# A change to a kernel

A Trainium2 kernel in raw Bass. Each change is traced through the code before it is run; then its result is given, and at the end why.

## The inputs

From the reference program:

~~~python
D_MODEL = 1024
BATCH = 1
SEQ = 256
DEPTH = 1
GRID_W = 64
CTX_LEN = 256
D_MIX = D_MODEL
D_FOURIER = D_MIX // 4
FOURIER_GROUPS = 4
D_FG = D_FOURIER // FOURIER_GROUPS
HEAD_DIM = 64
NA_HEADS = (D_MIX // 2) // HEAD_DIM
D_NA = NA_HEADS * HEAD_DIM
D_CONV = D_MIX - D_FOURIER - D_NA
CONV_WIDTH = 3
D_IN_PROJ = D_FOURIER + 3 * D_NA + 3 * D_CONV
NA_KH = 8
NA_KW = 16
NA_QB = 16
NA_KB = 32
N_GROUPS = 4
EXPERTS_PER_GROUP = 8
N_EXPERTS = N_GROUPS * EXPERTS_PER_GROUP
TOP_K = 2
D_EXPERT = 512
EPS = 1e-6
NEG_INF = -1e30
DEPTH_2 = 4
N_HEADS = D_MODEL // HEAD_DIM
SWA_KV_HEADS = max(1, N_HEADS // 8)
N_MIXERS = 3
SB_BLOCK = 128
MOBA_BLOCK = 256
MOBA_TOPK = 3
MOBA_QCHUNK = 16
SWA_WINDOW = 128
ROPE_THETA = 10000.0
D_FF = -(-8 * D_MODEL // (3 * 256)) * 256
_drawn_inputs = setup_inputs
def setup_inputs(seed=0):
    out = dict(first_inputs(seed))
    for name, value in second_inputs(seed + 1).items():
        if name != "x":
            out[name + "_2"] = value
    return out
def setup_inputs(seed=0):
    import zlib
    import numpy as np
    out = dict(_drawn_inputs(seed))
    spreads = {}
    factors = {'norm2': 2.68,
     'rpb': 8.0,
     'b_rg': 8.0,
     'b_re': 5.396,
     'norm_gain_2': 4.065,
     'moba_qk_gain_2': 8.0,
     'swa_qk_gain_2': 8.0,
     'swa_sinks_2': 200.0}
    for name, (base, spread) in spreads.items():
        noise = np.random.default_rng([zlib.crc32(name.encode()), seed]).standard_normal(out[name].shape)
        drawn = base * np.exp(spread * noise) if base else spread * noise
        out[name] = __import__('jax').numpy.asarray(drawn.astype(out[name].dtype))
    for name, factor in factors.items():
        out[name] = (out[name] * factor).astype(out[name].dtype)
    return out
~~~

## The kernel

This version passes the check below. Parts that the changes do not touch are left out, as marked.

~~~python
from contextlib import ExitStack
import numpy as np
import concourse.bass as bass
from concourse import mybir
F32 = mybir.dt.float32
F32R = mybir.dt.float32r
ALU = mybir.AluOpType
ACT = mybir.ActivationFunctionType
AX = mybir.AxisListType
P = 128
D = 1024
KT = D // P
T = 256
TT = T // P
HD = 64
# ... lines 16 to 21 left out
PAIRS = D // (2 * HD)
# ... lines 23 to 29 left out
MODS = 6 * KT
RING = 3
SLOT = 4096
# ... lines 33 to 36 left out
KINDS = ("sb", "moba", "swa", "sb")
# ... lines 38 to 62 left out
FIRST = {}
_at = 0
for _name, _n, _ in PHASES:
    FIRST[_name] = _at
    _at += _n
def build(nc, ins, out, subs=2 + 2 * LAYERS):
# ... lines 69 to 71 left out
    with ctx:
        offset = {}
        def sb(name, shape):
# ... lines 75 to 78 left out
        def sem(name):
            return ctx.enter_context(nc.semaphore(name))
        const = sb("const_sb", [P, N_CONST])
        vec = sb("vec_sb", [P, N_VEC])
        ring = [sb(f"ring{s}", [P, SLOT]) for s in range(RING)]
        ada_ring = [sb(f"ada_ring{s}", [P, SLOT]) for s in range(3)]
        ada_rows = sb("ada_rows", [P, N_HEAD, T])
        xT = sb("xT", [P, KT, T])
        xsq = sb("xsq", [P, KT, T])
        xn = sb("xn", [P, KT, T])
        hT = sb("hT", [P, KT, T])
        rinv = sb("rinv", [P, T])
        mixT = sb("mixT", [P, KT, T])
        work = sb("work", [P, 3, 4 * 2 * T])
        gact = [sb(f"gact{s}", [P, 2, T]) for s in range(RING)]
        mod = sb("mod", [P, MODS])
        modc = sb("modc", [P, 2 * KT])
        gain = sb("gain", [P, 3, KT])
        c_wide = sb("c_wide", [P, KT, 32])
        c2_wide = sb("c2_wide", [P, KT, 32])
        qk = sb("qk", [P, 2 * T])
        qn = sb("qn", [P, 2 * T])
        qr = sb("qr", [P, 2 * T])
        vv = sb("vv", [P, 4, P])
        stat = sb("stat", [P, 8, 4])
        wf = sb("wf", [P, 2, T])
        wr = sb("wr", [P, KT, G + E])
        logit = sb("logit", [P, TT, G + E])
        small = sb("small", [P, 16, TT])
        comb = sb("comb", [P, TT, E])
        combT = sb("combT", [E, T])
        comb_e = sb("comb_e", [E, T])
        most = sb("most", [P, 1])
        win = ctx.enter_context(nc.sbuf_tensor("win", [P, 1], mybir.dt.int32))
        bank = [ctx.enter_context(nc.psum_tensor(f"bank{i}", [P, 512], F32)) for i in range(8)]
# ... lines 114 to 124 left out
        def split_views(ring, xsq, xn, hT, mixT, work, qk, qn, qr, vv):
            v = {"xsq": xsq, "hT": hT}
            v["whi"] = [(mixT if f < 2 else xn)[:, 4 * (f % 2):4 * (f % 2) + 4, :].rearrange("p a (b n) -> p (a b) n", n=P) for f in range(4)]
            v["whd"] = [b[:, 0:P * (hi - lo)] for b, lo, hi in zip(
                (flat(mixT)[:, 0:4 * T], flat(mixT)[:, 4 * T:], flat(vv), flat(work)[:, FT * T:]), parts, parts[1:])]
            v["hid_hi"] = [b[:, :].rearrange("p (t n) -> p t n", t=2) for b in (qk, qn, qr)] + [
# ... lines 131 to 136 stand in the diff
        part = split_views([as_parts(f"ring{s}", [P, SLOT]) for s in range(RING)],
                           *(as_parts(n, [P, KT, T]) for n in ("xsq", "xn", "hT", "mixT")), as_parts("work", [P, 3, 4 * 2 * T]),
                           *(as_parts(n, [P, 2 * T]) for n in ("qk", "qn", "qr")), as_parts("vv", [P, 4, P]))
        hid = full["hid"]
        mix_hi = nc.alloc_sbuf_tensor_at("mix_hi", [P, KT, T], F32R, offset=offset["work"] + 4 * 4096)
        mix_lo = nc.alloc_sbuf_tensor_at("mix_lo", [P, KT, T], F32R, offset=offset["mixT"])
# ... lines 143 to 148 stand in the diff
        pick = flat(mixT)[:, 0:TT * PACK * CAP].rearrange("p (t n) -> p t n", t=TT)
        spread = flat(mixT)[:, T:2 * T].rearrange("p (t n) -> p t n", t=TT)
        spreadT = flat(mixT)[:, 2 * T:3 * T]
        ye = flat(mixT)[:, 3 * T:4 * T]
# ... lines 153 to 165 left out
        landed = [sem(f"landed{s}") for s in range(RING)]
        used = [sem(f"used{s}") for s in range(RING)]
        loaded, const_loaded, rest_loaded, ctx_loaded, x_loaded, bias_loaded, side_loaded, head_loaded, head_used = (
            sem(n) for n in ("loaded", "const_loaded", "rest_loaded", "ctx_loaded", "x_loaded", "bias_loaded", "side_loaded", "head_loaded", "head_used"))
        ada_landed = [sem(f"ada_landed{s}") for s in range(3)]
        ada_used, ada_taken, mods_taken = sem("ada_used"), sem("ada_taken"), sem("mods_taken")
        rows_ready, ada_cols = sem("rows_ready"), sem("ada_cols")
        silu_done, mods_done, mods_step, mods_ready = (sem(n) for n in ("silu_done", "mods_done", "mods_step", "mods_ready"))
        sq_ready, ssq_done, ln_ms, rinv_ready, xn_ready, h_ready = (
            sem(n) for n in ("sq_ready", "ssq_done", "ln_ms", "rinv_ready", "xn_ready", "h_ready"))
        y_done, x_done = sem("y_done"), sem("x_done")
        bias_masked = sem("bias_masked")
        mix_proj, mix_act, mix_dve, dft_pe, dft_act = (sem(n) for n in ("mix_proj", "mix_act", "mix_dve", "dft_pe", "dft_act"))
        na = {n: sem("na_" + n) for n in (
            "qk_proj", "qk_ready", "v_ready", "scores", "s_ready", "mx", "m_ready", "e_ready", "rs", "p_ready",
            "t_done", "pt_act", "pt_dve", "o_done", "o_ready", "ada_row", "ada_done", "ada_ready")}
        sk = {n: sem("sb_" + n) for n in (
            "qk_proj", "qk_ready", "v_ready", "scores", "zm_ready", "abs", "exp", "ln", "sp_ready", "suffix",
            "w_ready", "a_ready", "o_done", "o_ready")}
        sf = {n: sem("sf_" + n) for n in (
            "qk_proj", "raw", "ssum", "ln", "rinv", "qn_ready", "rope", "rot", "qr_ready", "v_ready", "scores",
            "s_ready", "mx", "m_ready", "sink_in", "e_ready", "rs", "p_ready", "t_done", "pt_act", "pt_dve",
            "o_done", "o_ready")}
        sw = {n: sem("sw_" + n) for n in ("k_proj", "squared", "sin_ready", "k_ready")}
        route_done, route_act, route_step, hot_ready, top_ready, sel_ready, ranked, win_ready = (
            sem(n) for n in ("route_done", "route_act", "route_step", "hot_ready", "top_ready", "sel_ready", "ranked", "win_ready"))
        tok_turned, tok_act, tok_dve, zeroed, y_sum = (sem(n) for n in ("tok_turned", "tok_act", "tok_dve", "zeroed", "y_sum"))
        comb_turned, comb_ready, comb_sel, comb_bc, moe_gu, moe_silu, moe_mul, moe_hid = (
            sem(n) for n in ("comb_turned", "comb_ready", "comb_sel", "comb_bc", "moe_gu", "moe_silu", "moe_mul", "moe_hid"))
# ... lines 195 to 201 stand in the diff
        stored = sem("stored")
        block = ctx.enter_context(nc.Block())
        def slot(n):
            return ring[n % RING]
        def split_count(i, step, down=False):
            return (GU + KT) * i + (GU if down else 0) + step
        def wait_chunk(eng, n, r=0):
            eng.wait_ge(landed[n % RING], 16 * (n // RING + 1) + 16 * r)
        def wait_used(eng, n, r=0):
            eng.wait_ge(used[n % RING], n // RING + 1 + r)
# ... lines 212 to 223 left out
        def moe_branches(eng, expert, packed, before=None):
# ... lines 225 to 240 left out
        def group(j):
            return j * 2 // PAIRS
        GROUP = 3
        GROUPS = {"attn": ((6, 0), (6, T), (7, 0), (7, T)), "pairs": ((0, 0), (0, T), (2, 0), (2, T)),
                  "ffn": ((6, 0), (6, T), (7, 0), (7, T)), "down": ((4, 0), (4, T), (0, 0), (0, T)),
                  "norm2": ((1, 0), (1, T), (2, 0), (2, T)), "final": ((0, 0), (0, T), (1, 0), (1, T))}
        def group_bank(place, c):
            b, at = GROUPS[place][c]
            return bank[b][:, at:at + T] if c < GROUP else bank[b][:, at:at + 4 * GROUP]
        def ada_slot(m):
# ... lines 251 to 256 stand in the diff
        @block.sync
        def _(sp):
            sp.dma_start(vec[:, :], ins["vec"]).then_inc(loaded, 16)
            const_first, const_rest = const[:, 0:N_FIRST], const[:, N_FIRST:]
            between = [((const_first, ins["const"][:, 0:N_FIRST], const_loaded), (xT[:, :, :], ins["xT"], x_loaded)),
# ... lines 262 to 265 left out
            for name, count, width in phases:
                n0 = FIRST[name]
# ... lines 268 to 284 left out
            sp.dma_start(out, xT[:, :, :]).then_inc(stored, 16)
            sp.wait_ge(stored, 16)
        @block.gpsimd
        def _(pool):
# ... lines 289 to 292 left out
            for m in range(12 * LAYERS):
                if m == 0:
                    pool.wait_ge(head_used, 1)
                if m == 1:
                    wait_used(pool, FIRST["out_0"] - RING)
# ... lines 298 to 303 left out
        def _(pe):
            mm = nc.tensor.matmul
            def norm(e):
                b = norm_bank(e)
                for k in range(KT):
                    pe.wait_ge(sq_ready, KT * e + k + 1)
                    m = mm(b[:, 0:T], cst("ones"), xsq[:, k, :], start=k == 0, stop=k == KT - 1)
                m.then_inc(ssq_done, 1)
            def project(dst, w, lo, h, ready=None):
                for k in range(KT):
                    if ready is not None:
                        pe.wait_ge(h_ready, ready + k + 1)
                    m = mm(dst, w[:, k, lo:lo + P], h[:, k, :], start=k == 0, stop=k == KT - 1)
                return m
            def rows(dst, w, lo, n, h, t0=0, t1=TT):
                for t in range(t0, t1):
                    for k in range(KT):
                        m = mm(dst[:, t, :], h[:, k, t * P:(t + 1) * P], w[:, k, lo:lo + n], start=k == 0, stop=k == KT - 1)
                return m
            def split_product(dst, w, x, start, stop):
                for a, b in ((0, 0), (0, 1), (1, 0)):
                    m = mm(dst, w[a], x[b], start=start and (a, b) == (0, 0), stop=stop and a == 1)
                return m
            def chunk3(n, cols):
                return slot(n)[:, 0:KT * cols].rearrange("p (k n) -> p k n", k=KT)
            def out_proj(i):
                g = 4 * i + 3
                for c in range(2):
                    n = FIRST[f"out_{i + 1}"] + c
                    if c == 1:
                        group_columns(g, "pairs")
# ... lines 335 to 341 stand in the diff
                            m = split_product(bank[(4 + 4 * c + f) % 8][:, 0:T], (w_out_hi[f][:, k, :], part["w_gu"](n, f)[:, k, :]),
                                              (mix_hi[:, k, :], mix_lo[:, k, :]), k == 0, k == KT - 1)
                        m.then_inc(y_done if f < 3 else used[n % RING], 1)
            MIX_TILES = ((0, 0), (0, T), (2, 0), (2, T), (1, 0), (1, T), (6, 0), (7, 0))
            MIX_ORDER = (0, 1, 6, 7, 2, 3, 4, 5)
            def mix_out(d, k0, k1):
                n = FIRST["out_0"] + d // 4
# ... lines 349 to 351 left out
                for k in MIX_ORDER[k0:k1]:
                    m = mm(bank[b][:, at:at + T], chunk3(n, 512)[:, k, d % 4 * P:(d % 4 + 1) * P], mixT[:, k, :],
# ... lines 354 to 370 left out
            def ada(n, dst, r=0):
                wait_chunk(pe, n, r)
                four_tiles(dst, c_wide, chunk3(n, 512)).then_inc(used[n % RING], 1)
# ... lines 374 to 391 left out
            norm(0)
            ada(2, bank[6][:, 0:T])
            pe.wait_ge(ln_ms, 1)
            norm(1)
# ... lines 396 to 404 left out
            rows(bank[0][:, :].rearrange("p (t n) -> p t n", t=TT), chunk3(n, 512), 0, T, hT).then_inc(mix_proj, 1)
            project(bank[1][:, 0:T], chunk3(n, 512), 256, hT)
            project(bank[1][:, T:2 * T], chunk3(n, 512), 384, hT).then_inc(used[n % RING], 1)
# ... lines 408 to 411 left out
            project(bank[2][:, T:2 * T], chunk3(n, 512), 128, hT).then_inc(mix_proj, 1)
            pe.wait_ge(rinv_ready, 2)
            project(bank[3][:, 0:T], chunk3(n, 512), 256, hT)
            project(bank[3][:, T:2 * T], chunk3(n, 512), 384, hT).then_inc(used[n % RING], 1)
# ... lines 416 to 437 left out
            def na_pair(j, first, last):
                s = slot(n0)
                r = j
                if not last:
# ... lines 442 to 447 left out
                    project(bank[2][:, 0:T], w, P, hcT).then_inc(na["qk_proj"], 1)
# ... lines 449 to 452 left out
                    rows(v4[:, 2:4, :], w, 2 * P, P, hcT).then_inc(used[n0 % RING], 1)
# ... lines 454 to 496 left out
            for d in range(6):
                m = mix_out(d, KT - 1, KT)
                if d % 2:
                    m.then_inc(used[FIRST["out_0"] % RING] if d == 3 else y_done, 1)
            for d in range(6, KT):
                mix_out(d, 0, KT).then_inc(used[(FIRST["out_0"] + 1) % RING] if d == 7 else y_done, 1)
            if subs > 1:
# ... lines 504 to 506 left out
                rows(bank[0][:, 0:TT * (G + E)].rearrange("p (t n) -> p t n", t=TT), wr, 0, G + E, hT).then_inc(route_done, 1)
# ... lines 508 to 544 left out
                def gate_up_half(e, h, c):
# ... lines 546 to 551 left out
                    m.then_inc(used[(n0 + c) % RING], 1)
                def pack(p, first=False, last=False):
                    for h in range(PACK):
# ... lines 555 to 576 left out
                        m.then_inc(used[(n0 + 2) % RING], 1)
# ... lines 578 to 582 left out
                def expert(e):
# ... lines 584 to 587 left out
                    for f in range(FT_E):
                        if f == 3:
                            pe.wait_ge(moe_hid, 4 * e + 1)
                        for half in range(2):
                            for k in range(KT):
                                at = f * T + half * P
                                m = mm(bank[f % 3][:, half * T:(half + 1) * T], half_gu(k // 4)[:, k % 4, at:at + P], hT[:, k, :],
                                       start=k == 0, stop=k == KT - 1)
                                if (f, half, k) == (FT_E - 1, 1, 3):
                                    m.then_inc(used[n0 % RING], 1)
                        m.then_inc(moe_gu if f < FT_E - 1 else used[(n0 + 1) % RING], 1)
# ... lines 599 to 605 left out
                    m.then_inc(used[(n0 + 2) % RING], 1)
# ... lines 607 to 612 left out
                group_rows(1, "final")
                norm(3)
                group_columns(1, "final")
            for i in layers:
# ... lines 617 to 633 stand in the diff
                        pe.wait_ge(sk["sp_ready"], j)
                        for h in range(2):
                            sp_ = soft_l[:, 2 + h, :]
                            mm(bank[6 + h][:, 0:T], cst("suffix"), sp_[:, 0:T], start=True, stop=False, skip_group_check=True)
                            mm(bank[6 + h][:, P:T], cst("ones"), sp_[:, T:TRI], start=False, stop=True, skip_group_check=True)
                            m = mm(bank[6 + h][:, T:TRI], cst("suffix"), sp_[:, T:TRI], start=True, stop=True, skip_group_check=True)
# ... lines 640 to 646 stand in the diff
                        for h in range(2):
                            m = values(bank[3], h, range(TT), tri, probT_l)
                        m.then_inc(sk["o_done"], 1)
                    if not last:
                        pe.wait_ge(sk["qk_ready"], j + 1)
# ... lines 652 to 655 left out
                        m.then_inc(sk["scores"], 1)
                def sf_pair(step, r, first=False, last=False):
                    j = step + RING * r + base
                    n = n0 + step
                    if not last:
                        wait_chunk(pe, n, r)
                        w = chunk3(n, 3 * P)
                        project(bank[0][:, 0:T], w, 0, hT, x0 if first else None)
# ... lines 664 to 672 left out
                    if not last:
                        project(bank[0][:, T:2 * T], w, P, hT).then_inc(sf["qk_proj"], 1)
                        pe.wait_ge(sf["v_ready"], j)
                        v2 = bank[1][:, 0:T].rearrange("p (t n) -> p t n", t=TT)
                        rows(v2, w, 2 * P, P, hT, 0, 1)
                        pe.wait_ge(sf["raw"], 2 * j + 2)
                        mm(bank[2][:, :], cst("headones"), xsq[:, 0:2, :], start=True, stop=True).then_inc(sf["ssum"], 1)
                        rows(v2, w, 2 * P, P, hT, 1, 2).then_inc(used[n % RING], 1)
# ... lines 681 to 696 left out
                def swa_keys():
                    n = FIRST["kv"]
                    wait_chunk(pe, n)
                    w = chunk3(n, 3 * P)
                    project(bank[0][:, 0:T], w, 0, hT, x0)
                    project(bank[0][:, T:2 * T], w, P, hT).then_inc(sw["k_proj"], 1)
                    rows(bank[1][:, 0:T].rearrange("p (t n) -> p t n", t=TT), w, 2 * P, P, hT).then_inc(used[n % RING], 1)
                    pe.wait_ge(sw["squared"], 1)
                    mm(bank[2][:, :], cst("headones"), xsq[:, 0:2, :], start=True, stop=True).then_inc(sf["ssum"], 1)
                def swa_query(j, k0, k1):
# ... lines 707 to 712 left out
                    if k1 == KT:
                        m.then_inc(used[n % RING] if j % 4 == 3 else sf["qk_proj"], 1)
                def swa_square_sum(j):
                    pe.wait_ge(sw["squared"], j + 2)
                    mm(bank[2][:, 0:T], cst("headones"), xsq[:, 0, :], start=True, stop=True).then_inc(sf["ssum"], 1)
# ... lines 718 to 744 left out
                def swa():
# ... lines 746 to 755 left out
                    for j in range(1, PAIRS + 2):
                        if j < PAIRS:
                            swa_query(j, 0, KT // 2)
                        if j <= PAIRS:
                            swa_rotate(j - 1)
                        if j < PAIRS:
                            swa_query(j, KT // 2, KT)
                        if j <= PAIRS:
                            swa_scores(j - 1)
                        if j == PAIRS + 1:
# ... lines 766 to 768 left out
                        if j < PAIRS:
# ... lines 770 to 772 left out
                if KINDS[i] == "swa":
                    swa()
                    pe.wait_ge(o_low, PAIRS * (i + 1) - 1)
                else:
                    pair = sb_pair if KINDS[i] == "sb" else sf_pair
# ... lines 778 to 780 left out
                    steps(pe, 1, PAIRS, pair)
                    pair(PAIRS, 0, last=True)
                    pe.wait_ge(o_low, PAIRS * (i + 1) - 1)
# ... lines 784 to 786 left out
                norm(5 + 2 * i)
                if i + 1 in layers:
                    group_rows(4 * i + 4, "ffn")
                n0 = FIRST[f"gu_{i}"]
                def gate_up(step, r):
                    n = n0 + step
                    s = step % RING
                    if step >= RING:
                        pe.wait_ge(ffn_hid, GU * i + step - (RING - 1) + RING * r)
                    for f in range(4):
# ... lines 797 to 803 stand in the diff
                        m.then_inc(tile_done if f < 3 else used[n % RING], 1)
                for step in range(RING):
                    gate_up(step, 0)
                    if step == 0 and i + 1 in layers:
                        group_columns(4 * i + 4, "ffn")
# ... lines 809 to 813 left out
                n1 = FIRST[f"down_{i}"]
                def down(step, r):
# ... lines 816 to 819 left out
                    for f in range(4):
                        pe.wait_ge(w_lo, 4 * split_count(i, step, True) + f + 1 + 4 * RING * r)
                        for k in range(parts[f], parts[f + 1]):
# ... lines 823 to 825 left out
                            m = split_product(b[:, 0:T], (part["whd"][f][:, at:at + P], part["w_down"](n, f)[:, at:at + P]),
                                              (part["hid_hi"][k // 2][:, k % 2, :], part["hid"][:, k, :]), k == 0, k == FT - 1)
                        m.then_inc(tile_done if f < 3 else used[n % RING], 1)
# ... lines 829 to 834 left out
        def _(act):
            A = nc.scalar.activation
            def copy(o, i):
                return nc.scalar.copy(o, i)
# ... lines 839 to 842 left out
            def norm(e, src, ready, out_t, g, shift, between=None, high=None):
                for k in range(KT):
                    if ready:
                        act.wait_ge(ready[0], ready[1] + (k + 1) * ready[2])
                    A(xsq[:, k, :], src[:, k, :], ACT.Square).then_inc(sq_ready, 1)
                if between:
                    between()
                act.wait_ge(ssq_done, e + 1)
                A(lnms, norm_bank(e)[:, 0:T], ACT.Ln, scale=1.0 / D, bias=cst("eps")).then_inc(ln_ms, 1)
                act.wait_ge(ln_ms, e + 1)
                A(rinv[:, :], lnms, ACT.Exp, scale=-0.5).then_inc(rinv_ready, 1)
                for k in range(KT):
                    act.wait_ge(xn_ready, KT * e + k + 1)
                    if high is not None:
                        A(part["xsq"][:, k, :], xn[:, k, :], ACT.Identity, bias=shift(k)).then_inc(h_hi, 1)
                    else:
                        A(out_t[:, k, :], xn[:, k, :], ACT.Identity, scale=g(k), bias=shift(k)).then_inc(h_ready, 1)
# ... lines 860 to 869 left out
            def gcol(i):
                return lambda k: gain[:, i, k:k + 1]
            def scol(t, lo):
                return lambda k: t[:, lo + k:lo + k + 1]
            for e, src, src_loaded in ((0, xT, x_loaded), (1, ctxT, ctx_loaded)):
# ... lines 875 to 879 left out
                for k in range(KT):
                    A(xsq[:, k, :], src[:, k, :], ACT.Square).then_inc(sq_ready, 1)
# ... lines 882 to 891 left out
            copy(qr[:, :], bank[0][:, :]).then_inc(dft_act, 1)
            act.wait_ge(mix_proj, 2)
            copy(gact[0][:, :, :], bank[2][:, :].rearrange("p (t n) -> p t n", t=2)).then_inc(mix_act, 1)
            act.wait_ge(dft_pe, 1)
            copy(soft[:, 0, :], bank[4][:, :])
            copy(soft[:, 1, :], bank[5][:, :]).then_inc(dft_act, 1)
            act.wait_ge(dft_pe, 2)
            copy(prob[:, 0, 0:T], bank[6][:, 0:T])
            copy(prob[:, 1, 0:T], bank[7][:, 0:T]).then_inc(dft_act, 1)
            act.wait_ge(dft_pe, 3)
            copy(mixT[:, 0, :], bank[4][:, 0:T])
            copy(mixT[:, 1, :], bank[5][:, 0:T]).then_inc(dft_act, 1)
            def na_pair(j, first, last):
# ... lines 905 to 909 left out
                if not last:
                    act.wait_ge(na["qk_proj"], j + 1)
                    copy(qk[:, :], bank[0][:, :])
                    copy(qn[:, 0:T], bank[2][:, 0:T]).then_inc(na["qk_ready"], 1)
                if not first:
                    act.wait_ge(na["t_done"], j)
                    for q in range(2):
                        m = copy(probT[:, 0, :].rearrange("p (k q n) -> p k q n", k=4, q=2)[:, :, q, :],
# ... lines 918 to 920 left out
                    copy(mixT[:, 1 + j, :], bank[3][:, 0:T]).then_inc(na["o_ready"], 1)
# ... lines 922 to 925 left out
            if subs > 1:
                act.wait_ge(mods_ready, 2)
                norm(2, xT, (x_done, 0, 1), hT, gcol(2), scol(mod, 3 * KT))
# ... lines 929 to 934 left out
                for b in range(2):
                    m = copy(htok[:, 0, b * 512:(b + 1) * 512], bank[4 + b][:, :])
                m.then_inc(tok_act, 1)
                n0 = FIRST["moe"]
                def pack(p, first=False, last=False):
                    for h in range(PACK):
# ... lines 941 to 944 left out
                        copy(spreadT, bank[3][:, 0:T]).then_inc(spread_taken, 1)
                        wait_used(act, n0 + 2, e)
                        copy(ye, bank[2][:, T:2 * T]).then_inc(y_taken, 1)
# ... lines 948 to 957 left out
                norm(3, xT, (x_done, KT, 1), xT, lambda k: vc("normf", k, 1), lambda k: cst("zero"), lambda: group_out(1, "final"))
            for i in layers:
                if i == 0:
                    ready = (h_ready, KT * 3, 1)
# ... lines 962 to 975 stand in the diff
                    if not first:
                        act.wait_ge(sk["zm_ready"], j)
                        A(lne, soft_l[:, 0:2, 0:TRI], ACT.Abs).then_inc(sk["abs"], 1)
                        act.wait_ge(sk["abs"], j)
                        A(lne, lne, ACT.Exp, scale=-1.0).then_inc(sk["exp"], 1)
                        act.wait_ge(sk["exp"], j)
# ... lines 982 to 995 stand in the diff
                        cast_out(0, 2)
                        cast_out(0, 3)
                def sf_pair(step, r, first=False, last=False):
                    j = step + RING * r + base
# ... lines 1000 to 1011 left out
                    if not last:
                        act.wait_ge(sf["qk_proj"], j + 1)
                        b2 = bank[0][:, :].rearrange("p (t n) -> p t n", t=2)
                        copy(qk[:, :], bank[0][:, :]).then_inc(sf["raw"], 1)
                        A(xsq[:, 0:2, :], b2, ACT.Square).then_inc(sf["raw"], 1)
# ... lines 1017 to 1021 left out
                    if not first:
                        act.wait_ge(sf["t_done"], j)
                        copy(probT_l[:, 0, 0:TRI], bank[6][:, 0:TRI]).then_inc(sf["pt_act"], 1)
# ... lines 1025 to 1027 left out
                        copy(mix_hi[:, j - 1 - base, :], bank[3][:, 0:T]).then_inc(sf["o_ready"], 1)
# ... lines 1029 to 1036 left out
                def swa_raw(j):
                    if j % 4 == 3:
                        wait_used(act, FIRST["qs"] + j // 4)
                    else:
                        act.wait_ge(sf["qk_proj"], base + j - j // 4 + 1)
                    copy(qk[:, j % 2 * T:(j % 2 + 1) * T], bank[j % 2][:, 0:T])
                    A(xsq[:, 0, :], bank[j % 2][:, 0:T], ACT.Square).then_inc(sw["squared"], 1)
# ... lines 1044 to 1051 left out
                def swa():
                    act.wait_ge(sw["k_proj"], 1)
                    copy(k_raw, bank[0][:, :])
                    A(xsq[:, 0:2, :], pair_of(bank[0]), ACT.Square).then_inc(sw["squared"], 1)
# ... lines 1056 to 1058 left out
                    for j in range(1, PAIRS + 2):
# ... lines 1060 to 1063 left out
                        if j >= 2:
                            act.wait_ge(sf["t_done"], base + j - 1)
                            copy(probT_l[:, 0, 0:TRI], bank[6][:, 0:TRI]).then_inc(sf["pt_act"], 1)
                        if j == PAIRS + 1:
                            cast_out(0, 1)
                        if j < PAIRS:
                            swa_inverse(j + 2, bank[2][:, 0:T], xn[:, 0, :], xn[:, 2, :])
                        if j >= 2:
                            act.wait_ge(sf["o_done"], base + j - 1)
                            copy(mix_hi[:, j - 2, :], bank[3][:, 0:T]).then_inc(sf["o_ready"], 1)
                        if j <= PAIRS:
# ... lines 1075 to 1077 left out
                if KINDS[i] == "swa":
                    swa()
                else:
                    pair = sb_pair if KINDS[i] == "sb" else sf_pair
                    pair(0, 0, first=True)
                    steps(act, 1, PAIRS, pair)
                    pair(PAIRS, 0, last=True)
                group_out(4 * i + 3, "pairs")
                for f in range(4):
                    if f < 3:
                        act.wait_ge(y_done, 3 + 6 * i + f + 1)
                    else:
                        wait_used(act, FIRST[f"out_{i + 1}"])
# ... lines 1091 to 1094 left out
                n0 = FIRST[f"gu_{i}"]
                n1 = FIRST[f"down_{i}"]
                def split(step, r, f, down=False):
# ... lines 1098 to 1102 left out
                    copy((part["whd"] if down else part["whi"])[f], (full["w_down"] if down else full["w_gu"])(n, f)).then_inc(w_hi, 1)
# ... lines 1104 to 1112 left out
                        split(step, r, f)
                def first_split():
                    wait_chunk(act, n0)
                    for f in range(2):
# ... lines 1117 to 1123 stand in the diff
                silu_tables()
                for step in range(1, RING):
                    gate_up(step, 0)
                steps(act, RING, GU, gate_up)
                def hidden(p):
                    act.wait_ge(ffn_hid, GU * i + p + 1)
                    copy(part["hid_hi"][p], hid[:, 2 * p:2 * p + 2, :]).then_inc(f_hi, 1)
# ... lines 1131 to 1152 left out
        def _(dve):
            V = nc.vector
            count = {}
            def then(ins, s):
                count[s] = count.get(s, 0) + 1
# ... lines 1158 to 1160 left out
            def normalise(e):
                dve.wait_ge(rinv_ready, e + 1)
                for k in range(KT):
                    V.tensor_tensor(xn[:, k, :], xT[:, k, :], rinv[:, :], ALU.mult).then_inc(xn_ready, 1)
            def normalise_split(e, before, g, shift):
                def scaled(k):
                    V.scalar_tensor_tensor(xn[:, k, :], xT[:, k, :], gain[:, g, k:k + 1], rinv[:, :], ALU.mult, ALU.mult).then_inc(xn_ready, 1)
                dve.wait_ge(rinv_ready, e + 1)
                for k in range(3):
                    scaled(k)
                for k in range(KT):
                    dve.wait_ge(h_hi, before + k + 1)
                    V.scalar_tensor_tensor(part["hT"][:, k, :], xn[:, k, :], mod[:, shift + k:shift + k + 1], part["xsq"][:, k, :].bitcast(F32),
                                           ALU.add, ALU.subtract).then_inc(h_lo, 1)
                    if k + 3 < KT:
                        scaled(k + 3)
# ... lines 1177 to 1220 left out
            def na_pair(j, first, last):
# ... lines 1222 to 1242 left out
                if not last:
                    wait_used(dve, FIRST["na"] + 1, j)
                    V.tensor_copy(ada_rows[:, 0, :], bank[2][:, 0:T])
                    wait_used(dve, FIRST["na"] + 2, j)
# ... lines 1247 to 1249 left out
                    wait_used(dve, FIRST["na"], j)
# ... lines 1251 to 1260 left out
            V.scalar_tensor_tensor(gain[:, 2, :], mod[:, 4 * KT:5 * KT], 1.0, vc("norm2"), ALU.add, ALU.mult).then_inc(mods_ready, 1)
            for d, (b, at) in enumerate(((0, 0), (0, T), (2, 0), (2, T), (1, 0), (1, T), (6, 0), (7, 0))):
                if d == 2 or d == 7:
                    wait_used(dve, FIRST["out_0"] + d // 4)
# ... lines 1265 to 1280 left out
            if subs > 1:
# ... lines 1282 to 1299 left out
                V.tensor_tensor(R(0, G), lg, B(S(0), G), ALU.subtract).then_inc(hot_ready, 1)
# ... lines 1301 to 1308 left out
                V.tensor_tensor(S(7), S(6), S(4), ALU.subtract).then_inc(top_ready, 1)
# ... lines 1310 to 1333 left out
                n0 = FIRST["moe"]
# ... lines 1335 to 1364 left out
                def expert(e):
                    V.tensor_scalar(comb_e[:, :], combT[:, :], const[0:E, bass.ds(CONST["ident"][0] + e, 1)], None,
                                    ALU.mult).then_inc(comb_sel, 1)
                    for f in range(FT_E):
# ... lines 1369 to 1371 left out
                        if f == 0:
                            dve.wait_ge(comb_bc, e + 1)
                            wait_used(dve, FIRST["moe"] + 2 - RING, e)
                        V.tensor_tensor(hid[:, f, :], gact[f % 3][:, 1, :], bank[3][:, 0:T], ALU.mult).then_inc(moe_hid, 1)
                moe_branches(dve, expert, packed, take_comb)
                wait_used(dve, FIRST["moe"] + 3 * E - 1)
                for d in range(KT):
                    V.scalar_tensor_tensor(xT[:, d, :], bank[4 + d // 2][:, (d % 2) * T:(d % 2 + 1) * T],
                                           mod[:, 5 * KT + d:5 * KT + d + 1], xT[:, d, :], ALU.mult, ALU.add).then_inc(x_done, 1)
# ... lines 1381 to 1394 stand in the diff
                def values(k, step, r, j, first):
                    if not first:
# ... lines 1397 to 1402 stand in the diff
                    if not first:
                        dve.wait_ge(sk["scores"], j)
# ... lines 1405 to 1410 stand in the diff
                        if last:
                            low_out(0, 0)
                        dve.wait_ge(sk["suffix"], j)
                        for h in range(2):
                            m = V.tensor_tensor(prob_l[:, 2 + h, 0:TRI], soft_l[:, h, 0:TRI], bank[6 + h][:, 0:TRI], ALU.subtract)
# ... lines 1416 to 1421 stand in the diff
                        low_mix(sk, j, j - 1 - base)
                    if last:
                        low_out(0, 2)
                        low_out(0, 3)
                def sf_pair(step, r, first=False, last=False):
                    j = step + RING * r + base
                    kind = KINDS[i]
                    mask = cst("mask_" + kind)
                    if not first:
# ... lines 1431 to 1439 left out
                        snk = vec[:, bass.ds(VEC["sinks"][0] + 4 * PAIRS * (kind == "moba") + sink, 4)]
# ... lines 1441 to 1443 left out
                        V.tensor_tensor(stat[:, 4, :], snk, stat[:, 0, :], ALU.subtract).then_inc(sf["sink_in"], 1)
# ... lines 1445 to 1493 left out
                def swa_maxima(j):
# ... lines 1495 to 1505 left out
                    V.tensor_tensor(stat[:, 4, :], vc("sinks", 4 * j, 4), stat[:, 0, :], ALU.subtract).then_inc(sf["sink_in"], 1)
# ... lines 1507 to 1516 left out
                def swa():
# ... lines 1518 to 1525 left out
                    wait_used(dve, FIRST["kv"])
# ... lines 1527 to 1536 left out
                    for j in range(1, PAIRS + 2):
                        if j <= PAIRS:
# ... lines 1539 to 1542 left out
                        if j == PAIRS + 1:
# ... lines 1544 to 1547 left out
                        if j < PAIRS:
                            swa_normed(j)
                        if j <= PAIRS:
                            swa_scale(j - 1)
                    low_out(0, 1)
                    low_mix(sf, base + PAIRS, PAIRS - 1)
                    low_out(0, 2)
                    low_out(0, 3)
                if KINDS[i] == "swa":
                    swa()
                else:
                    pair = sb_pair if KINDS[i] == "sb" else sf_pair
                    pair(0, 0, first=True)
                    take_mods(4 * i + 2, "attn")
                    steps(dve, 1, PAIRS, pair)
                    pair(PAIRS, 0, last=True)
                for c in range(2):
                    for f in range(4):
                        update(c, f, FIRST[f"out_{i + 1}"] + c, 1 + i, 2)
# ... lines 1567 to 1572 left out
                def split(step, r, f, down=False):
                    dve.wait_ge(w_hi, 4 * split_count(i, step, down) + f + 1 + 4 * RING * r)
                    n = FIRST[f"down_{i}" if down else f"gu_{i}"] + step
                    if down:
                        m = V.tensor_tensor(part["w_down"](n, f), full["w_down"](n, f), part["whd"][f].bitcast(F32), ALU.subtract)
                    else:
                        m = V.tensor_tensor(part["w_gu"](n, f), full["w_gu"](n, f), part["whi"][f].bitcast(F32), ALU.subtract)
# ... lines 1580 to 1585 left out
                def gate_up(step, r):
                    for f in range(4):
                        if f == 2:
                            product(step - 1, r)
# ... lines 1590 to 1596 stand in the diff
                    gate_up(step, 0)
                    if step == 1 and i + 1 in layers:
                        take_mods(4 * i + 4, "ffn")
                steps(dve, RING, GU, gate_up)
                def hidden(p):
                    dve.wait_ge(f_hi, GU * i + p + 1)
                    two = slice(2 * p, 2 * p + 2)
                    V.tensor_tensor(part["hid"][:, two, :], hid[:, two, :], part["hid_hi"][p].bitcast(F32), ALU.subtract).then_inc(f_lo, 1)
# ... lines 1605 to 1614 left out
                def gated(step, r):
                    wait_used(dve, FIRST[f"down_{i}"] + step, r)
                    d = step + RING * r
                    x = xT[:, bass.ds(d, 1), :]
                    V.scalar_tensor_tensor(x, bank[5 + step % RING][:, 0:T].unsqueeze(1), mod[:, bass.ds(5 * KT + d, 1)], x,
# ... lines 1620 to 1630 left out
def constants():
# ... lines 1632 to 1649 left out
    sb = [k < q, k + P < q[:, P:]]
    col["mask_sb"] = np.where(np.concatenate(sb, 1), 0.0, NEG)
    rows = [(i[:, None] + a, np.arange(n)[None, :]) for a, n in ((0, P), (P, T))]
# ... lines 1653 to 1662 left out
    norm = 1.0 / np.sqrt(T * HD)
# ... lines 1664 to 1746 left out
~~~

## The check

Each version is built for the chip and then run in the instruction-level simulator with its race detector on. The run must end, and the outputs must be finite and agree with the reference within bounds. A version can fail by a data race, a semaphore race, a deadlock, NaN or inf, wrong values, a read of memory that it has not written, or a refusal by the build. The simulator fills memory that was never written with NaN and refuses most reads of bytes that still belong to an earlier tile. The race detector takes semaphore waits and drains, with what follows from them, as order. Queue order serves between TensorE's matmuls and transposes, except in the row-tile case below; on another engine it does not order a compute instruction's write after an earlier compute instruction's read, whatever the distance. It also counts as data races, when nothing orders them, two engines on one PSUM bank and 32-partition quadrant, reads included; two matmuls from different row tiles of one tiling mode into one bank and quadrant; and two Pool instructions in which different Q7 cores both read or both write the same 16 partitions, the cores being counted from each operand's start partition. A wait on an engine's compute instruction covers its earlier compute instructions. Most reads of SBUF or PSUM bytes last written under another tensor's name are refused, padding included.

## Change 1, to the kernel above

~~~diff
--- before.py
+++ after.py
@@ -131,6 +131,7 @@
                 b[:, 2 * c:2 * c + 2, :] for b in (xn, hT) for c in range(4)]
             v["hid"] = flat(work)[:, 0:FT * T].rearrange("p (f t) -> p f t", f=FT)
             v["w_gu"] = lambda n, f: ring[n % RING][:, :].rearrange("p (k n) -> p k n", k=KT)[:, :, f * P:(f + 1) * P]
+            v["w_pair"] = lambda n, f: ring[n % RING][:, 0:3 * KT * P].rearrange("p (k n) -> p k n", k=KT)[:, :, f * P:(f + 1) * P]
             v["w_down"] = lambda n, f: ring[n % RING][:, parts[f] * P:parts[f + 1] * P]
             return v
         full = split_views(ring, xsq, xn, hT, mixT, work, qk, qn, qr, vv)
@@ -143,6 +144,7 @@
         w_out_hi = [nc.alloc_sbuf_tensor_at("w_out_hi0", [P, KT, P], F32R, offset=offset["const_sb"] + 4 * CONST["dft"][0]),
                     nc.alloc_sbuf_tensor_at("w_out_hi1", [P, KT, P], F32R, offset=offset["gact0"])]
         w_out_hi = [t[:, :, :] for t in w_out_hi] + part["whi"][2:4]
+        w_pair_hi = (w_out_hi[1], w_out_hi[0], part["whi"][2])
         htok = flat(xn).rearrange("p (t d) -> p t d", t=TT)
         pos = logit[:, :, 0:E]
         xg = flat(xsq)[:, 0:KT * PACK * CAP].rearrange("p (k n) -> p k n", k=KT)
@@ -195,7 +197,7 @@
         picked, gathered, x_packed, spread_ready, spread_turned, spread_taken, e_silu, e_hidden, e_turned, e_taken, y_taken, y_spread = (
             sem(n) for n in ("picked", "gathered", "x_packed", "spread_ready", "spread_turned", "spread_taken", "e_silu", "e_hidden",
                              "e_turned", "e_taken", "y_taken", "y_spread"))
-        out_hi, out_lo, o_low = (sem(n) for n in ("out_hi", "out_lo", "o_low"))
+        attn_hi, attn_lo, o_low = (sem(n) for n in ("attn_hi", "attn_lo", "o_low"))
         w_hi, w_lo, h_hi, h_lo, f_hi, f_lo, tile_done = (
             sem(n) for n in ("w_hi", "w_lo", "h_hi", "h_lo", "f_hi", "f_lo", "tile_done"))
         ffn_silu, ffn_hid = sem("ffn_silu"), sem("ffn_hid")
@@ -251,6 +253,12 @@
             return (2, 1, 0)[m % 3]
         def norm_bank(e):
             return bank[4 if e == 2 or e > 4 and e % 2 else 3]
+        def pair_splits(layer):
+            return 8 * layer + 3 * PAIRS * sum(KINDS[i] == "sb" for i in range(layer))
+        def out_splits(layer):
+            return pair_splits(layer) + 3 * PAIRS * (KINDS[layer] == "sb")
+        def split_norms(layer, ffn):
+            return KT * (layer + sum(KINDS[i] == "sb" for i in range(layer + ffn)))
         def epoch(layer):
             kind = KINDS[layer] == "sb"
             return PAIRS * sum((KINDS[i] == "sb") == kind for i in range(layer))
@@ -335,7 +343,7 @@
                     for f in range(4):
                         if (c, f) == (1, 2):
                             pe.wait_ge(mods_taken, g + 1)
-                        pe.wait_ge(out_lo, 8 * i + 4 * c + f + 1)
+                        pe.wait_ge(attn_lo, out_splits(i) + 4 * c + f + 1)
                         for k in range(KT):
                             if (c, f, k) == (0, 0, KT - 1):
                                 pe.wait_ge(o_low, PAIRS * (i + 1))
@@ -617,17 +625,21 @@
                 norm(4 + 2 * i)
                 pe.wait_ge(mods_taken, 4 * i + 2)
                 group_rows(4 * i + 2, "attn")
-                x0 = KT * (4 + i)
+                x0 = KT * (4 + i - sum(KINDS[l] == "sb" for l in range(i)))
                 n0 = FIRST.get(f"pair_{i}")
                 base = epoch(i)
                 def sb_pair(step, r, first=False, last=False):
                     j = step + RING * r + base
                     n = n0 + step
                     if not last:
-                        wait_chunk(pe, n, r)
-                        w = chunk3(n, 3 * P)
-                        project(bank[0][:, 0:T], w, 0, hT, x0 if first else None)
-                        project(bank[0][:, T:2 * T], w, P, hT).then_inc(sk["qk_proj"], 1)
+                        for f in range(2):
+                            pe.wait_ge(attn_lo, pair_splits(i) + 3 * step + f + 1 + 3 * RING * r)
+                            for k in range(KT):
+                                if first and f == 0:
+                                    pe.wait_ge(h_lo, split_norms(i, False) + k + 1)
+                                m = split_product(bank[0][:, f * T:(f + 1) * T], (w_pair_hi[f][:, k, :], part["w_pair"](n, f)[:, k, :]),
+                                                  (part["xsq"][:, k, :], part["hT"][:, k, :]), k == 0, k == KT - 1)
+                        m.then_inc(sk["qk_proj"], 1)
                     if last:
                         group_rows(4 * i + 3, "pairs")
                     if not first:
@@ -640,7 +652,12 @@
                         m.then_inc(sk["suffix"], 1)
                     if not last:
                         pe.wait_ge(sk["v_ready"], j)
-                        rows(bank[1][:, 0:T].rearrange("p (t n) -> p t n", t=TT), w, 2 * P, P, hT).then_inc(used[n % RING], 1)
+                        pe.wait_ge(attn_lo, pair_splits(i) + 3 * step + 3 + 3 * RING * r)
+                        for t in range(TT):
+                            for k in range(KT):
+                                m = split_product(bank[1][:, t * P:(t + 1) * P], (part["xsq"][:, k, t * P:(t + 1) * P], part["hT"][:, k, t * P:(t + 1) * P]),
+                                                  (w_pair_hi[2][:, k, :], part["w_pair"](n, 2)[:, k, :]), k == 0, k == KT - 1)
+                        m.then_inc(used[n % RING], 1)
                     if not first:
                         pe.wait_ge(sk["v_ready"], j)
                         pe.wait_ge(sk["a_ready"], j)
@@ -797,7 +814,7 @@
                         pe.wait_ge(w_lo, 4 * split_count(i, step) + f + 1 + 4 * RING * r)
                         for k in range(KT):
                             if (step, f) == (0, 0):
-                                pe.wait_ge(h_lo, KT * i + k + 1)
+                                pe.wait_ge(h_lo, split_norms(i, True) + k + 1)
                             dst = bank[2 * s + f // 2][:, f % 2 * T:(f % 2 + 1) * T]
                             m = split_product(dst, (part["whi"][f][:, k, :], part["w_gu"](n, f)[:, k, :]), (part["xsq"][:, k, :], part["hT"][:, k, :]),
                                               k == 0, k == KT - 1)
@@ -962,14 +979,26 @@
                 else:
                     ready = (x_done, KT * (1 + 2 * i), 1)
                 act.wait_ge(mods_ready, 3 + 2 * i)
-                norm(4 + 2 * i, xT, ready, hT, gcol(0), scol(mod, 0))
+                n0 = FIRST.get(f"pair_{i}")
+                def cast_pair(step, r, f):
+                    if f == 0:
+                        wait_chunk(act, n0 + step, r)
+                    copy(w_pair_hi[f], full["w_pair"](n0 + step, f)).then_inc(attn_hi, 1)
+                def first_pair():
+                    for f in range(2):
+                        cast_pair(0, 0, f)
+                split_h = KINDS[i] == "sb"
+                norm(4 + 2 * i, xT, ready, hT, gcol(0), scol(mod, 0), first_pair if split_h else None, split_h or None)
+                if split_h:
+                    act.wait_ge(h_lo, split_norms(i, False) + 4)
+                    cast_pair(0, 0, 2)
                 group_out(4 * i + 2, "attn")
                 base = epoch(i)
                 def cast_out(c, f):
                     n = FIRST[f"out_{i + 1}"] + c
                     if f == 0:
                         wait_chunk(act, n)
-                    copy(w_out_hi[f], full["w_gu"](n, f)).then_inc(out_hi, 1)
+                    copy(w_out_hi[f], full["w_gu"](n, f)).then_inc(attn_hi, 1)
                 def sb_pair(step, r, first=False, last=False):
                     j = step + RING * r + base
                     lne = prob_l[:, 0:2, 0:TRI]
@@ -982,14 +1011,22 @@
                         A(lne, lne, ACT.Ln, bias=1.0).then_inc(sk["ln"], 1)
                     if last:
                         cast_out(0, 0)
+                    following = not last and step + 1 < PAIRS
                     if not last:
                         act.wait_ge(sk["qk_proj"], j + 1)
                         copy(qk[:, :], bank[0][:, :]).then_inc(sk["qk_ready"], 1)
+                    if following:
+                        cast_pair(step + 1, r, 0)
                     if not first:
                         act.wait_ge(sk["w_ready"], j)
                         A(probT_l[:, :, 0:TRI], prob_l[:, 2:4, 0:TRI], ACT.Exp).then_inc(sk["a_ready"], 1)
                         if last:
                             cast_out(0, 1)
+                    if following:
+                        cast_pair(step + 1, r, 1)
+                        wait_used(act, n0 + step, r)
+                        cast_pair(step + 1, r, 2)
+                    if not first:
                         act.wait_ge(sk["o_done"], j)
                         copy(mix_hi[:, j - 1 - base, :], bank[3][:, 0:T]).then_inc(sk["o_ready"], 1)
                     if last:
@@ -1117,7 +1154,7 @@
                         split(0, 0, f)
                 norm(5 + 2 * i, xT, (x_done, KT * (2 + 2 * i), 1), hT, gcol(2), scol(mod, 3 * KT), first_split, True)
                 for f in range(2, 4):
-                    act.wait_ge(h_lo, KT * i + 4 * (f - 1))
+                    act.wait_ge(h_lo, split_norms(i, True) + 4 * (f - 1))
                     split(0, 0, f)
                 if i + 1 in layers:
                     group_out(4 * i + 4, "ffn")
@@ -1381,14 +1418,13 @@
                 normalise(3)
                 take_mods(1, "final")
             for i in layers:
-                normalise(4 + 2 * i)
                 n0 = FIRST.get(f"pair_{i}")
                 base = epoch(i)
                 def low_out(c, f):
                     n = FIRST[f"out_{i + 1}"] + c
-                    dve.wait_ge(out_hi, 8 * i + 4 * c + f + 1)
+                    dve.wait_ge(attn_hi, out_splits(i) + 4 * c + f + 1)
                     V.tensor_tensor(part["w_gu"](n, f), full["w_gu"](n, f), w_out_hi[f][:, :, :].bitcast(F32),
-                                    ALU.subtract).then_inc(out_lo, 1)
+                                    ALU.subtract).then_inc(attn_lo, 1)
                 def low_mix(k, j, at):
                     dve.wait_ge(k["o_ready"], j)
                     V.tensor_tensor(mix_lo[:, at, :], bank[3][:, 0:T], mix_hi[:, at, :].bitcast(F32), ALU.subtract).then_inc(o_low, 1)
@@ -1397,6 +1433,17 @@
                         dve.wait_ge(k["o_done"], j)
                     wait_used(dve, n0 + step, r)
                     V.tensor_copy(vv[:, 0:2, :], bank[1][:, 0:T].rearrange("p (t n) -> p t n", t=TT)).then_inc(k["v_ready"], 1)
+                def low_pair(step, r, f):
+                    dve.wait_ge(attn_hi, pair_splits(i) + 3 * step + f + 1 + 3 * RING * r)
+                    V.tensor_tensor(part["w_pair"](n0 + step, f), full["w_pair"](n0 + step, f), w_pair_hi[f].bitcast(F32),
+                                    ALU.subtract).then_inc(attn_lo, 1)
+                if KINDS[i] == "sb":
+                    for f in range(2):
+                        low_pair(0, 0, f)
+                    normalise_split(4 + 2 * i, split_norms(i, False), 0, 0)
+                    low_pair(0, 0, 2)
+                else:
+                    normalise(4 + 2 * i)
                 def sb_pair(step, r, first=False, last=False):
                     j = step + RING * r + base
                     mask = cst("mask_sb")
@@ -1405,6 +1452,8 @@
                         for h in range(2):
                             m = V.scalar_tensor_tensor(soft_l[:, h, 0:TRI], bank[4 + h][:, 0:TRI], SCALE, mask, ALU.mult, ALU.add)
                         m.then_inc(sk["zm_ready"], 1)
+                        if not last:
+                            low_pair(step, r, 2)
                         dve.wait_ge(sk["ln"], j)
                         V.scalar_tensor_tensor(soft_l[:, 2:4, 0:TRI], soft_l[:, 0:2, 0:TRI], 0.0, prob_l[:, 0:2, 0:TRI],
                                                ALU.max, ALU.add).then_inc(sk["sp_ready"], 1)
@@ -1416,6 +1465,9 @@
                         m.then_inc(sk["w_ready"], 1)
                         if last:
                             low_out(0, 1)
+                    if not last and step + 1 < PAIRS:
+                        for f in range(2):
+                            low_pair(step + 1, r, f)
                     if not last:
                         values(sk, step, r, j, first)
                     if not first:
@@ -1590,7 +1642,7 @@
                         split(step, r, f)
                 for f in range(2):
                     split(0, 0, f)
-                normalise_split(5 + 2 * i, KT * i, 2, 3 * KT)
+                normalise_split(5 + 2 * i, split_norms(i, True), 2, 3 * KT)
                 for f in range(2, 4):
                     split(0, 0, f)
                 for step in range(1, RING):
~~~

### Trace

1. The hunks in order.
- `w_pair`: ring columns 0..3071, k=8, n=384, sliced per f.
- `w_pair_hi = (w_out_hi[1], w_out_hi[0], part["whi"][2])`: the gact0 area, the dft constant area, and xn tiles 0..3.
- `out_hi/out_lo` become `attn_hi/attn_lo`.
- New counters `pair_splits`, `out_splits`, `split_norms`; the out_proj wait is changed.
- PE: `x0` changed; sb q/k/v become split products into banks 0 and 1. The FFN `h_lo` wait is changed.
- ACT: `cast_pair`, `first_pair`, split norm for sb, casts of the following pair inside `sb_pair`.
- DVE: `low_pair`, and `normalise_split` for sb in place of `normalise`.

2. Do the totals on `attn_hi`/`attn_lo` agree? KINDS is sb, moba, swa, sb.
- Layer 0: pair_splits 0, out_splits 24, end 32.
- Layer 1: pair_splits 8+24=32, out_splits 32, end 40.
- Layer 2: 40, end 48.
- Layer 3: pair_splits 24+24=48, out_splits 72.
- ACT's order is (0,0),(0,1),(0,2),(1,0),(1,1),(1,2) and so on to (7,2), then the out casts.
- DVE issues `low_pair` in that order too: call s does (s,2), then (s+1,0) and (s+1,1). Each semaphore has one incrementing engine. The counts agree.

3. Do `h_hi`, `h_lo` and `h_ready` agree?
- split_norms: layer 0 attention 0, FFN 8; layer 1 FFN 16; layer 2 FFN 24; layer 3 attention 32, FFN 40. Six split norms of 8 end at 48.
- h_ready: norms 0..3 give 32. Layer 0 now adds none, so layer 1 needs x0=32, and 8*(4+1-1)=32. Layer 2: 8*(4+2-1)=40.
- For non-sb layers `split_h or None` gives None, so `if high is not None` still takes the h_ready branch. Closed.

4. Does the first norm read unready gain or mod on DVE? `scaled` now reads `gain[:, 0, k]`, which the same engine writes, and a same-engine read after write needs a wait (the Trainium skill, VectorE page). DVE waits `rinv_ready, e + 1`; ACT makes that rinv after `act.wait_ge(mods_ready, 3 + 2 * i)`. The chain DVE→ACT→PE→ACT→DVE covers the gain write, provided mods_ready marks it, as ACT's old read also required.

5. First casts: is the target memory free?
- `first_pair` runs after all eight squares. In layer 0 each waits h_ready of norm 3, which itself waited x_done of the MoE; DVE's gact reads precede that x_done. In layer 3 the squares wait the x_done of layer 2's FFN, after its gact work.
- In layer 0 the dft area was last needed by the early PE products, which ACT already waited on with dft_pe. Constants that sb needs again in layer 3 must survive layer 0's `cast_out(0, 0)`, so they lie outside this area.
- Both targets are written whole under the w_out_hi names before DVE and PE read them under those names.

6. `cast_pair(0, 0, 2)` writes xn tiles 0..3. Are their readers done?
- ACT waits `h_lo, split_norms(i, False) + 4`. The fourth h_lo ends DVE's reads of xn 0..3, and each h_lo waited the h_hi that ended ACT's own read. Later `scaled` calls write tiles 4..7 only.
- Deadlock? DVE's next need, `low_pair(0, 0, 2)`, comes after `normalise_split`, and h_lo 4 does not need that cast. Closed.

7. sb call 0.
- PE waits attn_lo 1, h_lo 1..8, attn_lo 2, and writes bank 0 in two consecutive groups. The second start clears bits only after the first group is complete.
- v waits attn_lo 3 and writes bank 1, then used.
- ACT: qk_proj 1, copy qk, cast(1,0), cast(1,1), wait_used, cast(1,2).
- DVE: low_pair(1,0) at attn_hi 4, (1,1) at 5, then values after used.
- PE's scores need qk_ready 1, which precedes the casts. PE's v needs nothing from call 0's casts. No cycle appears.
- ACT's `group_out` now follows the wait on h_lo, but it needs only rows that PE has already issued. The group lines left out are unchanged.

8. sb call 1.
- DVE: scores 1, zm_ready, low_pair(1,2) at attn_hi 6 (cast in ACT call 0), ln 1, sp_ready, suffix 1, w_ready, low_pair(2,0) at 7 and (2,1) at 8, then o_done 1 and used.
- ACT: ln 1, qk_proj 2, qk_ready 2, cast(2,0), w_ready 1, Exp, a_ready, cast(2,1), used of pair 1, cast(2,2), o_done 1.
- PE: attn_lo 4 and 5, qk_proj 2, sp_ready 1, suffix, attn_lo 6, v, a_ready 1, o_done 1, scores 2.
- Each wait is met by an earlier position on its producer; cast(2,1) comes after w_ready, which DVE gives before waiting for it.

9. Overwrites of the high parts. Casts 0 and 1 of the next pair follow qk_proj, whose increment sits on the last f=1 matmul; cast 2 follows `wait_used(act, n0 + step, r)`, on the last v matmul. DVE's reads of the high parts precede the attn_lo that PE waited on. A middle trip, step 3 with r=1 (pair 6), prepares pair 7: threshold 3*4+f+1+9 = 22+f, and pair 7 needs 21+f+1. It agrees.

10. Last trips. Pair 7 should have `following` false. That needs `steps` to pass step 7 to the tail rather than step 1 with r=2; its body is left out. In the last call `cast_out(0, 0)` writes w_out_hi[0], that is w_pair_hi[1]; qk_proj 8 was waited in call 7. `cast_out(0, 1)` is the same. `cast_out(0, 2)` reuses xn 0..3 after `o_done` 8, which PE issues after the v products of pair 7. Closed.

11. Does xsq, hT or xn meet another use during the pairs? In sb the printed code uses soft_l, prob_l, probT_l, qk, vv, mix_hi and mix_lo. mix_hi fills the last 8 KiB of work. probT_l has two planes (`prob_l[:, 2:4]` feeds it whole); 4+4+2 planes of 384 floats make 15 KiB, which fits the first 16 KiB. The allocation lines are left out, so this is consistent but not proven. The next squares into xsq wait x_done of the output update, after all PE reads.

12. Ring and legality. Full reads use the ring name, written by DMA; low parts are written under the parts name before PE reads them. The next load waits used, after PE's last read. PE operands are F32R on both sides, output F32 in PSUM, N 256 or 128. Casts are ACT SBUF to SBUF; subtractions are DVE, same shape. PE's dropped `wait_chunk` is covered by ACT's wait through attn_hi and attn_lo.

13. No fault follows from the printed lines. The riskiest new access is the cast of the value weights into xn 0..3, closed by the h_lo +4 wait for the first pair and by `wait_used` afterwards. What remains open is the unseen placement of probT_l and the tail of `steps`. The forecast is a pass.

Verdict before the run: it passes the check (chance of passing: 82 in 100).

### Result

The version passed the check. It also gave the right result on a Trainium2 chip.

## Why change 1 passed

A near version deadlocked:

~~~text
DeadlockException: Deadlock detected!
simulate(): machine quiescent with 51 timeline(s) still parked — deadlock:
  core 0 I-11637: parked on SemWait { wait: SyncWait { sync_type: semaphore, id: 173, ant_name: Some("sf_qk_proj"), wait_mode: sem_ge_imm, wait_value: Some(1), wait_reg: None }, receive_overhead_ns: 8 }
  core 0 I-14026: parked on SemWait { wait: SyncWait { sync_type: semaphore, id: 177, ant_name: Some("sf_rinv"), wait_mode: sem_ge_imm, wait_value: Some(1), wait_reg: None }, receive_overhead_ns: 7 }
[cut]
~~~

From that version to this one:

~~~diff
--- before.py
+++ after.py
@@ -626,5 +626,5 @@
                 pe.wait_ge(mods_taken, 4 * i + 2)
                 group_rows(4 * i + 2, "attn")
-                x0 = KT * (4 + i)
+                x0 = KT * (4 + i - sum(KINDS[l] == "sb" for l in range(i)))
                 n0 = FIRST.get(f"pair_{i}")
                 base = epoch(i)
~~~

The change could most easily have broken at the count between ACT's `h_ready` and PE's wait in a layer whose code it does not edit. By the code, a split norm takes the `if high is not None` branch and increments `h_hi`, so sb layer 0 no longer adds 8 to `h_ready`. Norms 0 to 3 give 32, and layer 1's norm brings 33 to 40. `x0 = KT * (4 + i - sum(KINDS[l] == "sb" for l in range(i)))` gives 8 * (4 + 1 - 1) = 32, so PE waits for 33 to 40.

The near version keeps `KT * (4 + i)` = 40, so the first q projection of layer 1 would wait for 41. Only layer 2's norm could raise the count to that, and ACT reaches it after layer 1.

The message shows a wait on `sf_qk_proj` at 1. That is the value of `act.wait_ge(sf["qk_proj"], j + 1)` at j = 0, since `epoch(1)` is 0. The parked `sf_rinv` wait at 1 is likely DVE's, further down the same chain. PE's own parked wait is likely among the cut lines. The deciding rule comes from the code: a wait threshold must not exceed the increments that can be made while the wait is still unmet.

The trace in hindsight. The forecast was right. Step 3 decided it: it recomputed x0 as 32 and 40 for layers 1 and 2, the very line the near version gets wrong. Step 6 is loose but true in "Later `scaled` calls write tiles 4..7 only": after the fourth `h_lo` the remaining calls are just `scaled(6)` and `scaled(7)`, so the closure stands. Step 13 ranked the cast into xn 0..3 as riskiest, not this count.

Step 10 rested on the left-out body of `steps`, step 11 on left-out allocation lines, and step 5 partly on inference about the constants and the `dft_pe` waits. The pass settles these for the simulator run; the correct chip result is separate evidence, and does not prove the absence of a race.

To carry over. When some layers move a stage from one semaphore to another, recompute the cumulative thresholds of the old semaphore in the layers that still use it, as with `x0` on `h_ready` for layers 1 and 2 here.
